# A change to a kernel

A Trainium2 kernel in raw Bass. Each change is traced through the code before it is run; then its result is given, and at the end why.

## The inputs

From the reference program:

~~~python
D_MODEL = 1024
BATCH = 1
SEQ = 256
DEPTH = 2
HEAD_DIM = 64
MOBA_HEADS = 8
MOBA_BLOCK = 256
MOBA_TOPK = 3
SB_HEADS = 8
MLA_HEADS = 8
MLA_Q_LORA = 256
MLA_KV_LORA = 128
MLA_NOPE = 64
MLA_ROPE = 32
MLA_V = 64
MLA_QK = MLA_NOPE + MLA_ROPE
ROPE_THETA = 500000.0
PARTIAL_ROT = HEAD_DIM // 4
Q_BLOCK = 128
D_FF = 2816
N_BRANCH = 3
BRANCH_W = 512
N_SUB = 3
EPS = 1e-6
MOBA_W = MOBA_HEADS * HEAD_DIM
SB_W = SB_HEADS * HEAD_DIM
SPLIT_1 = 3 * MOBA_W
SPLIT_2 = SPLIT_1 + 3 * SB_W
SPLIT_3 = SPLIT_2 + MLA_Q_LORA
SPLIT_4 = SPLIT_3 + MLA_KV_LORA
SPLIT_5 = SPLIT_4 + MLA_ROPE
N_IN = SPLIT_5 + N_BRANCH * D_MODEL
CHUNK = 64
N_MIXERS = 2
N_LAYERS_A = (DEPTH + 1) // 2
N_LAYERS_B = DEPTH // 2
A_HEADS = 8
A_HEAD_DIM = 64
A_V_DIM = 2 * A_HEAD_DIM
T5_BUCKETS = 32
T5_MAX_DIST = 1024
B_HEADS = 16
B_HEAD_DIM = D_MODEL // B_HEADS
LEFT_CHUNKS = 8
BAND = (LEFT_CHUNKS + 1) * CHUNK
MAX_REL = 256
N_EXPERTS = 16
N_GROUPS = 4
E_PER_GROUP = N_EXPERTS // N_GROUPS
TOPK_GROUPS = 1
def setup_inputs(seed=0):
    out = dict(first_inputs(seed))
    for name, value in second_inputs(seed + 1).items():
        if name != "x":
            out[name + "_2"] = value
    return out
def setup_inputs(seed=0):
    import zlib
    import numpy as np
    out = dict(_drawn_inputs(seed))
    spreads = {}
    factors = {'mla_q_norm': 3.23,
     'ada_b_2': 4.241,
     'norm_mix_g_2': 8.0,
     'norm_ffn_g_2': 3.979,
     't5_bias_2': 3.646,
     'a_q_gain_2': 8.0,
     'a_k_gain_2': 8.0,
     'a_lambda_2': 3.836,
     'a_subln_g_2': 8.0,
     'b_q_gain_2': 8.0,
     'b_k_gain_2': 8.0,
     'b_rel_bias_2': 8.0}
    for name, (base, spread) in spreads.items():
        noise = np.random.default_rng([zlib.crc32(name.encode()), seed]).standard_normal(out[name].shape)
        drawn = base * np.exp(spread * noise) if base else spread * noise
        out[name] = __import__('jax').numpy.asarray(drawn.astype(out[name].dtype))
    for name, factor in factors.items():
        out[name] = (out[name] * factor).astype(out[name].dtype)
    return out
~~~

## The kernel

This version passes the check below. Parts that the changes do not touch are left out, as marked.

~~~python
from contextlib import ExitStack
import math
import numpy as np
import concourse.bass as bass
from concourse import mybir
F32 = mybir.dt.float32
F32R = mybir.dt.float32r
ACT = mybir.ActivationFunctionType
ALU = mybir.AluOpType
AX = mybir.AxisListType.X
P = 128
S = 256
NT = S // P
D = 1024
KT = D // P
# ... lines 16 to 52 left out
SLOT_HEADS = 3 * NH
MIX_FILL = ([("J", j, half) for j in range(2, 6) for half in range(2)]
            + [("G", 2, 0, 0), ("G", 2, 0, 1), ("G", 2, 1, 0), ("G", 2, 1, 1), ("G", 0, 0, 0), ("G", 0, 0, 1),
               ("B", 2, 0), ("B", 2, 1), ("G", 0, 1, 0), ("G", 0, 1, 1), ("B", 0, 0), ("B", 0, 1),
               ("G", 1, 0, 0), ("G", 1, 0, 1), ("G", 1, 1, 0), ("G", 1, 1, 1), ("B", 1, 0), ("B", 1, 1)])
MIX_PRE = 8
MIX_CHUNKS = MIX_PRE + len(MIX_FILL)
MIX_HALVES = MIX_CHUNKS - 4
# ... lines 61 to 64 left out
def fill_blocks():
    blocks, of = [("J", 1)], []
    for what in MIX_FILL:
        key = what if what[0] == "B" else what[:-1]
        if key != blocks[-1]:
            blocks.append(key)
        of.append(len(blocks) - 1)
    return blocks, of
MIX_BLOCKS, FILL_BLOCK = fill_blocks()
def block_ends(s):
    return s == len(MIX_FILL) - 1 or FILL_BLOCK[s + 1] != FILL_BLOCK[s]
# ... lines 76 to 93 left out
class Heads:
# ... lines 95 to 98 left out
        for s, name, half in ((q_turns, "qT", 1), (k_turns, "kT", 1), (y_turns, "yT", 0)):
# ... lines 100 to 110 left out
    def counts(self):
        y = 2 if self.which == "a" else 0
        return dict(n=16, u=len(self.tr_at), th=4, tf=4 if y else 0, req=4 + y, src=4 + y, sq=4 + y, po=3, hu=9, fo=3,
# ... lines 114 to 124 left out
MAP_COUNTS = dict(n=16, u=len(MAP_TURNS), th=4, req=MAP_SUMS, src=MAP_SUMS, sq=MAP_SUMS, po=3, hu=9, fo=3, sc=16, mx=16,
# ... lines 126 to 143 left out
def make_plan():
    steps = []
    for l in range(DEPTH):
        steps += [("norm", 3 * l), ("ffn", 3 * l, FFN_BLOCKS, None), ("resid", 3 * l)]
        k = 3 * l + 1
        steps += [("norm", k), ("mixer", l), ("backT", "merged"), ("out", k), ("resid", k)]
# ... lines 150 to 154 left out
    kinds = ("n", "u", "th", "tf", "hid", "req", "src", "x", "sc", "pr", "ov", "st", "mg", "sq", "mx", "po", "hu", "fo")
    at = dict.fromkeys(kinds, 0)
    plan = []
    for step in steps:
        plan.append((step, dict(at)))
        kind = step[0]
        uses = {
            "norm": dict(u=4, th=4, tf=4, req=NT, src=2 * NT),
            "mixer": dict(n=MIX_CHUNKS, u=len(MIX_TR), th=8, tf=2, req=1, src=1, sc=24, mx=16, pr=24, ov=8, st=8, mg=4,
                          po=6, hu=MIX_HALVES, fo=len(MIX_BLOCKS)),
            "out": dict(n=4),
            "route": dict(u=1, th=1), "heads": (MAP_COUNTS if step[1] == "a" else BAND.counts()) if kind == "heads" else {},
            "backT": dict(u=4, th=4),
        }
        if kind == "ffn":
            nb = step[2]
            used = dict(n=3 * nb, u=nb, th=nb, hid=nb)
# ... lines 172 to 210 left out
def staging_slots(plan):
    used, slots = [0] * RING, []
    first = [b["n"] for step, b in plan if step[0] == "ffn" and step[3]]
    for n in range(plan[-1][1]["n"]):
        c = [n - n0 for n0 in first if 0 <= n - n0 < 3 * MOE_BLOCKS]
# ... lines 216 to 227 left out
def build(nc, wstream, ada_stream, c_in, xin, const_in, vec_in, bgate_in, lam_in, rbias_in, t5_in, rel_in, rw_in, out):
# ... lines 229 to 240 left out
    with ExitStack() as ctx:
# ... lines 242 to 253 left out
        hT_hi = sb("hT_hi", [P, KT, S], F32R)
        hT_lo = sb("hT_lo", [P, KT, S], F32R)
# ... lines 256 to 289 left out
        both = pair[:].rearrange("p a t c -> p a (t c)")
# ... lines 291 to 316 left out
        acc = ctx.enter_context(nc.psum_tensor("acc", [P, 4, 512], F32))
# ... lines 318 to 325 left out
        pe_used = sem("pe_used")
# ... lines 327 to 354 left out
        pre_out = sem("pre_out")
        rope_ready = sem("rope_ready")
        half_used = sem("half_used")
        fill_out = [sem("fill_out0"), sem("fill_out1")]
        e_ready = sem("e_ready")
        mg_ready = sem("mg_ready")
# ... lines 361 to 424 left out
        def _(sp):
# ... lines 426 to 439 left out
            def expert_chunk(n, n0):
# ... lines 441 to 444 left out
                elif n - n0 >= STAGES:
                    sp.wait_ge(pe_used, n0 + PARTS)
# ... lines 447 to 526 left out
        def _(pool):
# ... lines 528 to 546 left out
            for at, (step, b) in enumerate(plan):
# ... lines 548 to 555 left out
                elif kind == "mixer":
# ... lines 557 to 564 left out
        def _(act):
            ups = 0
            def hi(n, i=0, rounds=1):
                act.wait_ge(landed[slots[n][0]], 16 * (slots[n][1] + 1) + 16 * rounds * i)
                act.wait_ge(pe_used, n + 1 + STAGES * rounds * i)
                act.activation(w_hi[:, n % PARTS, :], stage[:, n % STAGES, :], ACT.Copy).then_inc(hi_ready, 1)
            def hi_half(n, h):
                if h == 0:
                    act.wait_ge(landed[slots[n][0]], 16 * (slots[n][1] + 1))
                    act.wait_ge(pe_used, n + 1)
# ... lines 575 to 616 left out
            def gated_square(b, k, t):
                if t:
                    act.wait_ge(pe_used, b["n"] + PARTS)
# ... lines 620 to 632 left out
            def ffn(b, nb, k):
# ... lines 634 to 644 left out
                def silu(g, i=0):
                    act.wait_ge(pe_used, n_b(g) + 1 + PARTS + STAGES * i)
# ... lines 647 to 651 left out
                def turn_hi(g, u, i=0):
                    act.wait_ge(tr_full, u + 1 + 2 * i)
                    if not isinstance(i, int) or g >= 1:
                        act.wait_ge(pe_used, n0 + 3 * g + 1 + 1 + PARTS + STAGES * i)
# ... lines 656 to 671 left out
                act.wait_ge(pe_used, n0 + 1 + PARTS)
# ... lines 673 to 724 left out
            def heads(b, hd):
                n0, m0, f0, per = b["n"], b["hu"], b["fo"], hd.maps
                windows = t5_in if hd.which == "a" else rel_in
                def half_done_at(c):
                    act.wait_ge(half_used, m0 + c - 5)
                def used(c):
                    act.wait_ge(pe_used, n0 + c + 1 + PARTS)
                def load_window(h):
                    act.dma_start(bias_in[:, h % 2, :], windows[h]).then_inc(bias_ld[h % 2], 16)
                def evac(j, banks):
                    act.activation(proj[:, :, 512 * j:512 * j + 512], banks, ACT.Copy).then_inc(pre_out, 1)
# ... lines 736 to 745 left out
                def evac_block(c, t):
                    j = {7: 1, 9: 3, 11: 5}[c]
                    used(c) if t else half_done_at(c)
                    act.activation(proj[:, t, 512 * j:512 * j + 512], acc[:, 1 + 2 * t, :], ACT.Copy).then_inc(fill_out[t], 1)
# ... lines 750 to 758 left out
                def y_high(half, r):
# ... lines 760 to 768 left out
                    act.activation(hT_hi[:, at:at + 2, :].rearrange("p a s -> p (a s)"), src, ACT.Copy).then_inc(th_ready, 1)
# ... lines 770 to 774 left out
                act.wait_ge(pre_out, b["po"] + 1)
# ... lines 776 to 780 left out
                act.wait_ge(pre_out, b["po"] + 2)
# ... lines 782 to 788 left out
                for s_ in range(hd.slots):
                    fills = hd.fills.get(s_, [])
                    early = hd.late != s_
# ... lines 792 to 794 left out
                    if early and s_ + 1 < hd.slots:
                        for a in range(per * (s_ + 1), per * (s_ + 2)):
                            weights(a)
                    for i in hd.squares[s_]:
                        if i < 4:
                            act.wait_ge(fill_out[1], f0 + i - 1)
# ... lines 801 to 804 left out
                    if not early:
# ... lines 806 to 815 left out
            def two_maps(b):
                n0, m0, f0 = b["n"], b["hu"], b["fo"]
                def used(c):
                    act.wait_ge(pe_used, n0 + c + 1 + PARTS)
                def load_window(h):
                    act.dma_start(bias_in[:, h % 2, :], t5_in[h]).then_inc(bias_ld[h % 2], 16)
                def evac(j, banks):
                    act.activation(proj[:, :, 512 * j:512 * j + 512], banks, ACT.Copy).then_inc(pre_out, 1)
                def square(i):
                    if i >= 2:
                        act.wait_ge(rs_req, b["req"] + i - 1)
                    if i < 4:
                        at, scale = 1024 * (i % 2) + 512 * (i // 2), HD ** -0.5
                        if i >= 2:
                            act.wait_ge(fill_out[1], f0 + i - 1)
# ... lines 831 to 835 left out
                def evac_block(c, t):
                    j = {7: 1, 9: 3, 11: 5}[c]
                    used(c) if t else act.wait_ge(half_used, m0 + c - 5)
                    act.activation(proj[:, t, 512 * j:512 * j + 512], acc[:, 1 + 2 * t, :], ACT.Copy).then_inc(fill_out[t], 1)
# ... lines 840 to 861 left out
                def y_high(half, r):
                    u, at = b["u"] + MAP_TR["yT", half, r], 4 * half + 2 * r
                    act.wait_ge(tr_free, u + 1 + 2)
                    act.activation(hT_hi[:, at:at + 2, :].rearrange("p a s -> p (a s)"), tf[:, r, :],
# ... lines 866 to 871 left out
                act.wait_ge(pre_out, b["po"] + 1)
# ... lines 873 to 877 left out
                act.wait_ge(pre_out, b["po"] + 2)
# ... lines 879 to 931 left out
            def mixer(b, l):
                n0, m0 = b["n"], b["hu"]
                c0 = 6 * 512
                def half_done_at(c):
                    act.wait_ge(half_used, m0 + c - 3)
                def used(c):
                    act.wait_ge(pe_used, n0 + c + 1 + PARTS)
                def evac(dst, src):
                    return act.activation(dst, src, ACT.Copy)
                def up_q(t, pair_):
                    v = pair_.rearrange("p a c -> p (a c)")
                    evac(proj[:, t, MQ:MQ + NH * QK_C], v[:, 0:NH * QK_C]).then_inc(pre_out, 1)
                def up_kv(t, pair_):
                    kv = pair_.rearrange("p a c -> p (a c)").rearrange("p (h e) -> p h e", h=NH)
                    evac(proj[:, t, MK:MK + NH * QK_C].rearrange("p (h e) -> p h e", h=NH)[:, :, 0:NOPE], kv[:, :, 0:NOPE])
                    evac(mv[:, t, :].rearrange("p (h e) -> p h e", h=NH), kv[:, :, NOPE:128]).then_inc(pre_out, 1)
                hi(n0 + 3)
                used(1)
                evac(proj[:, :, c0:PROJ_W], acc[:, 0:2, 0:PROJ_W - c0]).then_inc(pre_out, 1)
                act.wait_ge(pre_out, b["po"] + 1)
# ... lines 952 to 955 left out
                evac(proj[:, :, 0:512], acc[:, 2:4, :]).then_inc(pre_out, 1)
# ... lines 957 to 975 left out
                def evac_block(blk, c, t):
                    j = MIX_BLOCKS[blk][1]
                    used(c) if t else half_done_at(c)
                    evac(proj[:, t, 512 * j:512 * j + 512], acc[:, 2 + t, :]).then_inc(fill_out[t], 1)
# ... lines 980 to 998 left out
                def y_high(n, r):
                    if n == 1:
                        act.wait_ge(tr_free, b["u"] + MIX_TR["oT", 2 * NH // 2 + 2 * r + 1] + 1 + 2)
                        used(MIX_PRE + MIX_FILL.index(("B", 0, 1)))
                    else:
                        act.wait_ge(o_free, b["ov"] + (4 if n == 2 else 8))
                        used(MIX_PRE + MIX_FILL.index(("B", 2, 1)) if n == 0 else 5)
                    act.activation(split(yT_hi, r), mixed(n, r), ACT.Copy).then_inc(th_ready, 1)
                def sigmoid(blk):
                    n, half = MIX_BLOCKS[blk][1:]
                    i = MIX_GATES.index((n, half))
                    act.wait_ge(fill_out[1], b["fo"] + blk + 1)
# ... lines 1011 to 1021 left out
                for s_ in range(SLOT_HEADS):
                    c, blk = MIX_PRE + s_, FILL_BLOCK[s_]
                    kind_, ends = MIX_FILL[s_][0], block_ends(s_)
# ... lines 1025 to 1036 left out
                    if 0 < s_ < SLOT_HEADS - 2 and MIX_FILL[s_ - 1][0] == "G" and block_ends(s_ - 1):
# ... lines 1038 to 1058 left out
            for at, (step, b) in enumerate(plan):
                kind = step[0]
                if kind == "norm":
                    k = step[1]
                    chunks = k < 3 * DEPTH or (k - 3 * DEPTH) % 2 == 0
                    def high(r):
                        t, half = r // 2, r % 2
                        act.wait_ge(tf_ready, b["tf"] + r + 1)
                        act.activation(hT_hi[:, 4 * half:4 * half + 4, t * P:(t + 1) * P],
# ... lines 1068 to 1109 left out
                elif kind == "mixer":
                    mixer(b, step[1])
                elif kind == "backT":
                    take_hi(b, 4, hT_hi, True)
# ... lines 1114 to 1126 left out
        def _(dve):
# ... lines 1128 to 1155 left out
            def take_lo(b, rounds, dst_hi, dst_lo, cols=None, width=(512, 512, 512, 512)):
                def rest(r):
                    dve.wait_ge(th_ready, b["th"] + r + 1)
# ... lines 1159 to 1239 left out
            def ffn(b, k, nb):
                peeled, turns = block_order(nb)
                n0, g0, th0 = b["n"], b["hid"], b["th"]
# ... lines 1243 to 1298 left out
            def moe(b, k, l):
                n0, th0 = b["n"], b["th"]
# ... lines 1301 to 1320 left out
                def turned(p, j):
# ... lines 1322 to 1330 left out
                for p in range(PAIRS):
                    hidden(p, 0)
                    turned(p, 0)
                    hidden(p, 1)
                    extra(p)
                    turned(p, 1)
# ... lines 1337 to 1377 left out
            def heads(b, k, hd):
                n0, per = b["n"], hd.maps
                inv_at = {}
                def turned(*what):
# ... lines 1382 to 1400 left out
                def take_turn(name, half, r):
                    src = turned(name, half, r)
                    at = 4 * half + 2 * r
                    if name == "yT":
# ... lines 1405 to 1409 left out
                        dve.wait_ge(th_ready, b["th"] + i + 1)
                        dve.tensor_tensor(flat(hT_lo[:, at:at + 2, :]), src, flat(hT_hi[:, at:at + 2, :]).bitcast(F32),
# ... lines 1412 to 1418 left out
                def turn_weights(s_):
# ... lines 1420 to 1422 left out
                    dve.tensor_copy(probT[:, s_ % 2, :], turned("turn", s_)[:, 0:384]).then_inc(tr_free, 1)
# ... lines 1424 to 1476 left out
                for s_ in range(hd.slots):
                    early = hd.late != s_
                    if s_ >= 2:
                        emit(s_ - 2)
                    if early and s_ + 1 < hd.slots:
# ... lines 1482 to 1489 left out
                    if not early:
# ... lines 1491 to 1504 left out
            def two_maps(b):
                n0 = b["n"]
                def turned(*what):
# ... lines 1508 to 1529 left out
                def take_q(half, r):
                    at = 4 * half + 2 * r
                    src = turned("qT", half, r)
                    dve.tensor_scalar(flat(qk[:, at:at + 2, :]), src, col("a_q", 0), HD ** -0.5,
                                      ALU.mult, ALU.mult).then_inc(tr_free, 1)
                def take_k(half, r):
                    at = 8 + 4 * half + 2 * r
                    src = turned("kT", half, r)
                    dve.tensor_scalar(flat(qk[:, at:at + 2, :]), src, col("a_k", 0), None, ALU.mult).then_inc(tr_free, 1)
                def gain(half, r):
                    src = turned("yT", half, r)
                    dve.tensor_scalar(tf[:, r, :], src, col("subln", 0), 0.8, ALU.mult, ALU.mult).then_inc(tr_free, 1)
                def y_low(half, r):
                    at = 4 * half + 2 * r
                    dve.wait_ge(th_ready, b["th"] + 2 * half + r + 1)
                    dve.tensor_tensor(flat(hT_lo[:, at:at + 2, :]), tf[:, r, :], flat(hT_hi[:, at:at + 2, :]).bitcast(F32),
# ... lines 1546 to 1623 left out
            def mixer(b, l):
                n0, m0, f0 = b["n"], b["hu"], b["fo"]
# ... lines 1626 to 1634 left out
                dve.wait_ge(pre_out, b["po"] + 1)
# ... lines 1636 to 1651 left out
                dve.wait_ge(pre_out, b["po"] + 4)
# ... lines 1653 to 1659 left out
                dve.wait_ge(pre_out, b["po"] + 6)
# ... lines 1661 to 1672 left out
                def rope_p(t):
# ... lines 1674 to 1679 left out
                    dve.wait_ge(fill_out[t], f0 + 1)
# ... lines 1681 to 1720 left out
                def y_low(n, r):
                    i = 2 + 2 * BRANCHES.index(n) + r
                    dve.wait_ge(th_ready, b["th"] + i + 1)
                    dve.tensor_tensor(split(yT_lo, r), mixed(n, r), split(yT_hi, r).bitcast(F32),
                                      ALU.subtract).then_inc(y_ready, 1)
                def take_block(s_, t):
                    kind_, n, half = MIX_BLOCKS[FILL_BLOCK[s_]]
                    blk, c = FILL_BLOCK[s_], MIX_PRE + s_
                    dve.wait_ge(pe_used, n0 + c + 1 + PARTS) if t else dve.wait_ge(half_used, m0 + c - 3)
                    i = MIX_GATES.index((n, half))
                    cols = slice(512 * half, 512 * half + 512)
                    z = (tok if n == 2 else z_mix)[:, t, cols]
                    if kind_ == "G":
                        dve.wait_ge(bg_in[i % 2], 16 * (3 * l + i // 2 + 1))
                        dve.tensor_tensor(z, acc[:, 2 + t, :], tf[:, i % 2, :], ALU.add).then_inc(fill_out[t], 1)
                        return
                    dve.wait_ge(e_ready, len(MIX_GATES) * l + i + 1)
                    dve.tensor_tensor(z, z, acc[:, 2 + t, :], ALU.mult).then_inc(fill_out[t], 1)
                    if n != 2:
                        dve.wait_ge(fill_out[t], f0 + blk + 1)
                        ins = dve.tensor_tensor(tok[:, t, cols], tok[:, t, cols], z, ALU.add)
                        if n == 1:
                            ins.then_inc(mg_ready, 1)
                        else:
                            own(ins)
                def enter(s_):
                    if s_ < NH:
                        soft_max_in(b, s_, cst("causal"), QK_C ** -0.5)
                    elif s_ < 2 * NH:
                        soft_max_in(b, s_, cst("causal"), HD ** -0.5)
                    else:
                        take_z(s_)
                enter(0)
                for s_ in range(SLOT_HEADS):
                    mine = MIX_FILL[s_][0] != "J" and block_ends(s_)
                    if s_ + 1 < SLOT_HEADS:
# ... lines 1757 to 1762 stand in the diff
                        rope_p(s_)
                        if s_ == 1:
# ... lines 1765 to 1771 stand in the diff
                    for what in SLOT_TURNS.get(s_, []):
                        at = 2 * what[1] + (8 if what[0] == "sT" else 0)
                        copy_turn(what, flat(qk[:, at:at + 2, :]))
                    if s_ and s_ % 2 == 0:
                        emit(s_ // 2 - 1)
                    if s_ < 2 * NH:
                        turn_weights(s_)
                    if s_ + 1 < 2 * NH:
                        divide(s_ + 1)
                    if 2 * NH <= s_ + 1 < SLOT_HEADS:
                        add_soft(s_ + 1)
                    if 2 * NH <= s_ < SLOT_HEADS - 1:
                        argument(s_)
                    if s_ == SLOT_HEADS - 1:
                        emit(s_ // 2)
                        for what in SLOT_SPLITS[SLOT_HEADS]:
                            y_low(*what)
                    if mine:
                        take_block(s_, 1)
                lo(n0 + MIX_PRE + SLOT_HEADS + 1)
                for s_ in range(SLOT_HEADS, len(MIX_FILL)):
                    for t in range(NT):
                        take_block(s_, t)
                    lo(n0 + MIX_CHUNKS + s_ - SLOT_HEADS)
            def residual(k, b, t, after=None):
# ... lines 1797 to 1800 left out
                for h in range(2):
# ... lines 1802 to 1808 left out
                    else:
                        dve.wait_ge(pe_used, b["n"] + PARTS)
# ... lines 1811 to 1826 left out
            for at, (step, b) in enumerate(plan):
                kind = step[0]
                if kind == "norm":
# ... lines 1830 to 1840 left out
                    def rest(r):
                        t, half = r // 2, r % 2
                        at = (slice(None), slice(4 * half, 4 * half + 4), slice(t * P, (t + 1) * P))
                        dve.wait_ge(th_ready, b["th"] + r + 1)
                        dve.tensor_tensor(hT_lo[at], tf[:, (b["tf"] + r) % 2, :].rearrange("p (c s) -> p c s", c=4),
                                          hT_hi[at].bitcast(F32), ALU.subtract).then_inc(tr_free, 1)
# ... lines 1847 to 1903 left out
                elif kind == "mixer":
                    mixer(b, step[1])
                elif kind == "backT":
                    take_lo(b, 4, hT_hi, hT_lo)
# ... lines 1908 to 1966 left out
        def _(pe):
# ... lines 1968 to 1973 left out
            def chunk_wait(n, i=0, rounds=1):
                pe.wait_ge(chunk_ready, n + 1 + STAGES * rounds * i)
# ... lines 1976 to 1989 left out
            def first_columns(b, dst, width=512):
                for t in range(NT):
                    for part in range(2):
                        r, n = 2 * t + part, b["n"] + part
                        s = n % PARTS
                        if t == 0:
                            chunk_wait(n)
                        pe.wait_ge(th_ready, b["th"] - 3 + r)
                        for k in range(4):
                            lhs = hT_hi[:, 4 * part + k, t * P:(t + 1) * P]
                            for w in (w_hi, w_lo):
                                pe.matmul(dst(t), lhs, w[:, s, k * 512:k * 512 + width], start=r % 2 == 0 and k == 0 and w is w_hi,
                                          stop=False, skip_group_check=True)
                        pe.wait_ge(tr_free, b["u"] - 1 + r)
                        for k in range(4):
                            ins = pe.matmul(dst(t), hT_lo[:, 4 * part + k, t * P:(t + 1) * P],
                                            w_hi[:, s, k * 512:k * 512 + width], start=False, stop=r % 2 == 1 and k == 3,
                                            skip_group_check=True)
                        if t:
                            ins.then_inc(pe_used, 1)
                        if t == 0:
                            norm_round(b["u"] - 4, b["tf"] - 4, 2 + part, b["src"] - 4)
            def columns(n, dst, k0, kts, first, last, width=512, src=(hT_hi, hT_lo), i=0, pitch=512, ready=None,
                        only=range(NT)):
                chunk_wait(n, i)
                s = n % PARTS
                for t in only:
                    if ready:
                        ready(t)
                    for k in range(kts):
                        c = slice(k * pitch, k * pitch + width)
                        lhs = [v[:, k0 + k, t * P:(t + 1) * P] for v in src]
                        ins = mm3(dst(t), lhs[0], lhs[1], w_hi[:, s, c], w_lo[:, s, c], first and k == 0, last and k == kts - 1)
                if t:
                    ins.then_inc(pe_used, 1)
            def last_rows(n, t, lhs):
                s = n % PARTS
                for h in range(2):
                    for k in range(2):
                        l_hi, l_lo = lhs(k, t)
# ... lines 2030 to 2034 left out
            def row_part(n, t, ks, lhs, last):
                s = n % PARTS
                for k in ks:
                    l_hi, l_lo = lhs(k, t)
                    for h in range(2):
                        c = slice(k * D + h * 512, k * D + (h + 1) * 512)
                        ins = mm3(acc[:, 2 * t + h, :], l_hi, l_lo, w_hi[:, s, c], w_lo[:, s, c], False, last and k == 1)
                return ins
            def rows(n, lhs, first, last, i=0, rounds=1):
                chunk_wait(n, i, rounds)
                s = n % PARTS
                for t in range(NT):
                    for k in range(2):
                        l_hi, l_lo = lhs(k, t)
                        for h in range(2):
                            c = slice(k * D + h * 512, k * D + (h + 1) * 512)
                            ins = mm3(acc[:, 2 * t + h, :], l_hi, l_lo, w_hi[:, s, c], w_lo[:, s, c],
                                      first and k == 0, last and k == 1)
                    if last and t == 0:
                        ins.then_inc(half_done, 1)
                ins.then_inc(pe_used, 1)
            def merged(r):
                return [tok[:, t, (2 * r + k) * P:(2 * r + k + 1) * P] for k in range(2) for t in range(NT)]
            def high_rows(n, lhs, turned):
                pe.wait_ge(th_ready, turned)
                chunk_wait(n)
                s = n % PARTS
                for t in range(NT):
                    for k in range(2):
                        for h in range(2):
                            c = slice(k * D + h * 512, k * D + (h + 1) * 512)
                            for w in (w_hi, w_lo):
                                pe.matmul(acc[:, 2 * t + h, :], lhs(k, t)[0], w[:, s, c], start=k == 0 and w is w_hi, stop=False,
                                          skip_group_check=True)
            def low_rows(n, lhs):
                s = n % PARTS
                for t in range(NT):
                    for k in range(2):
                        for h in range(2):
                            c = slice(k * D + h * 512, k * D + (h + 1) * 512)
                            ins = pe.matmul(acc[:, 2 * t + h, :], lhs(k, t)[1], w_hi[:, s, c], start=False, stop=False,
                                            skip_group_check=True)
                ins.then_inc(pe_used, 1)
            def turn(u, srcs, i=0, per=0, scaled=None):
                if scaled is None:
                    pe.wait_ge(tr_free, u + 1 + per * i)
                else:
                    pe.wait_ge(tf_ready, scaled)
                for j, src in enumerate(srcs):
                    rows_ = src.shape[-1]
                    ins = pe.transpose(tr[0:rows_, u % 2, j * P:(j + 1) * P], src, ident)
                ins.then_inc(tr_full, 1)
            def ffn(b, nb, k=None):
# ... lines 2088 to 2097 left out
                def down(n, g, first=False, last=False, i=0):
                    pe.wait_ge(tr_free, hidden_turn(b["u"], g) + 1 + 2 + 2 * i)
                    rows(n, lambda k, t: tuple(v[:, (2 * k + t) * P:(2 * k + t + 1) * P] for v in (hid_hi, hid_lo)),
                         first, last, i)
# ... lines 2102 to 2122 left out
                def of(hi_part, lo_part):
                    return lambda k, t: tuple(v[:, (2 * k + t) * P:(2 * k + t + 1) * P] for v in (hi_part, lo_part))
                prev, last = n0 + 3 * g + 1, n0 + 3 * g + 2
                pe.wait_ge(tr_free, hidden_turn(b["u"], g - 1) + 1 + 2)
                chunk_wait(prev)
                row_part(prev, 0, (0,), of(hid_hi, hid_lo), False)
                turn_hidden(g)
                row_part(prev, 0, (1,), of(hid_hi, hid_lo), False)
                pe.wait_ge(tr_free, hidden_turn(b["u"], g) + 1 + 2)
                chunk_wait(last)
                last_rows(last, 0, of(end_hi, end_lo))
                row_part(prev, 1, (0, 1), of(hid_hi, hid_lo), False).then_inc(pe_used, 1)
                row_part(last, 1, (0, 1), of(end_hi, end_lo), True).then_inc(pe_used, 1)
            def moe(b, l):
# ... lines 2137 to 2218 left out
                def scatter(p, h):
                    taken(("y", p, h))
                    for t in range(NT):
                        lhs = pickT[:, p // 2 % 2, p % 2, t * P:(t + 1) * P]
                        ins = small_mm(acc[:, 2 * t + h, :], lhs, y_parts[h][0][:], p == 0, False)
                        if p == PAIRS - 1 and h == 0 and t == 0:
                            ins.then_inc(chunk_ready, 1)
                        ins = small_mm(acc[:, 2 * t + h, :], lhs, y_parts[h][1][:], False, p == PAIRS - 1)
# ... lines 2227 to 2230 left out
                pe.nop().then_inc(pe_used, 3 * MOE_BLOCKS)
# ... lines 2232 to 2249 left out
            def moe_dense(b):
# ... lines 2251 to 2253 left out
                def up(p, j, e, i):
# ... lines 2255 to 2257 left out
                    for half in range(2):
# ... lines 2259 to 2261 left out
                        for t in range(NT):
                            for k in range(4):
                                for part in (hT_hi, hT_lo):
                                    lhs = part[:, 4 * half + k, t * P:(t + 1) * P].bitcast(F32)
                                    ins = small_mm(gu[:, t, :], lhs, expert_part(n, n0, e, k),
                                                   half == 0 and k == 0 and part is hT_hi,
                                                   half == 1 and k == 3 and part is hT_lo)
# ... lines 2269 to 2272 left out
                def down(p, i, last):
                    pe.wait_ge(tr_free, u0 + 4 * p + 3 + 1 + 2 + 4 * i)
                    for h in range(2):
# ... lines 2276 to 2278 left out
                        for e in range(2):
                            for t in range(NT):
                                for k in range(4):
                                    ins = small_mm(acc[:, 2 * t + h, :], hid_e[e][:, k, t * P:(t + 1) * P],
                                                   expert_part(n, n0, e, k),
                                                   isinstance(i, int) and p == 0 and e == 0 and k == 0,
                                                   last and e == 1 and k == 3)
                                if last and h == 1 and e == 1 and t == 0:
                                    ins.then_inc(half_done, 1)
                    ins.then_inc(whole_done if last else chunk_ready, 1 if last else PER_PAIR)
                def expert_pair(p, i=0, last=False):
# ... lines 2290 to 2293 left out
                    down(p, i, last)
                pe.nop().then_inc(pe_used, 3 * MOE_BLOCKS)
                for p in range(PAIRS):
                    expert_pair(p, last=p == PAIRS - 1)
                pe.wait_ge(whole_done, moe_first.index(n0) + 1)
                pe.nop().then_inc(chunk_ready, PER_PAIR)
            def small_mm(dst, lhs, rhs, start=True, stop=True):
                return pe.matmul(dst, lhs, rhs, start=start, stop=stop, skip_group_check=True)
            def heads(b, hd):
                n0, f0, per = b["n"], b["fo"], hd.maps
# ... lines 2304 to 2308 left out
                def half(c, t, dst, k0, first, last):
                    n = n0 + c
                    if t == 0:
                        chunk_wait(n)
                    for k in range(4):
                        cols = slice(k * 512, (k + 1) * 512)
                        lhs = [v[:, k0 + k, t * P:(t + 1) * P] for v in (hT_hi, hT_lo)]
                        ins = mm3(dst, *lhs, w_hi[:, n % PARTS, cols], w_lo[:, n % PARTS, cols], first and k == 0, last and k == 3)
                    return ins
# ... lines 2318 to 2327 left out
                def fill(c, t):
                    dst = acc[:, 1 + 2 * t, :]
                    if c == 12:
                        if t == 0:
                            copied("yT", 0, 1)
                        pe.wait_ge(fill_out[t], f0 + 3)
                        ins = half(c, t, dst, 0, True, False)
                    else:
                        part = c % 2
                        if part == 0:
                            pe.wait_ge(fill_out[t], f0 + (c - 6) // 2)
                        ins = half(c, t, dst, 4 * part, part == 0, part == 1)
                    ins.then_inc(pe_used if t else half_used, 1)
# ... lines 2341 to 2362 left out
                def out(s_):
# ... lines 2364 to 2368 left out
                    if s_ == 0:
                        pe.wait_ge(pre_out, b["po"] + 3)
                    elif s_ == hd.slots // 2:
                        pe.wait_ge(fill_out[1], f0 + 3)
# ... lines 2373 to 2378 left out
                pe.wait_ge(pre_out, b["po"] + 1)
# ... lines 2380 to 2385 left out
                pe.wait_ge(pre_out, b["po"] + 3)
                scores_for(0)
                for s_ in range(hd.slots):
                    early = hd.late != s_
                    halves = hd.fills.get(s_, [])
                    cut = (len(halves) + 1) // 2
                    if early:
                        scores_for(s_ + 1)
                    for c, t in halves[:cut]:
                        fill(c, t)
                    for what in hd.turns[s_]:
                        take_turn(*what)
                    if not early:
                        scores_for(s_ + 1)
                    turn_weights(s_)
                    for c, t in halves[cut:]:
                        fill(c, t)
                    if s_:
                        out(s_ - 1)
                last = hd.slots - 1
                out(last)
                pe.wait_ge(o_free, b["ov"] + last)
                half(13, 0, acc[:, 0, :], 0, True, False).then_inc(half_used, 1)
                take_turn("yT", 1, 0)
                take_turn("yT", 1, 1)
                half(13, 1, acc[:, 2, :], 0, True, False).then_inc(pe_used, 1)
                copied("yT", 1, 1)
                half(14, 0, acc[:, 1, :], 4, False, True).then_inc(half_used, 1)
                half(14, 1, acc[:, 3, :], 4, False, True).then_inc(pe_used, 1)
                half(15, 0, acc[:, 0, :], 4, False, True).then_inc(half_done, 1)
                half(15, 1, acc[:, 2, :], 4, False, True).then_inc(pe_used, 1)
            def two_maps(b):
                n0, f0 = b["n"], b["fo"]
# ... lines 2419 to 2422 left out
                def part(c, t, dst, k0, ks, first, last):
                    n = n0 + c
                    chunk_wait(n)
                    for k in ks:
                        cols = slice(k * 512, (k + 1) * 512)
                        lhs = [v[:, k0 + k, t * P:(t + 1) * P] for v in (hT_hi, hT_lo)]
                        ins = mm3(dst, *lhs, w_hi[:, n % PARTS, cols], w_lo[:, n % PARTS, cols], first and k == 0, last and k == 3)
                    return ins
                def fill(c, t):
                    dst = acc[:, 1 + 2 * t, :]
                    if c == 12:
                        if t == 0:
                            pe.wait_ge(map_split, 2)
                        pe.wait_ge(fill_out[t], f0 + 3)
                        ins = part(c, t, dst, 0, range(4), True, False)
                    else:
                        if c % 2 == 0:
                            pe.wait_ge(fill_out[t], f0 + (c - 6) // 2)
                        ins = part(c, t, dst, 4 * (c % 2), range(4), c % 2 == 0, c % 2 == 1)
                    ins.then_inc(pe_used if t else half_used, 1)
# ... lines 2443 to 2463 left out
                def out(s_):
# ... lines 2465 to 2469 left out
                    if s_ == MAPS // 2:
                        pe.wait_ge(fill_out[1], f0 + 3)
# ... lines 2472 to 2477 left out
                pe.wait_ge(pre_out, b["po"] + 1)
# ... lines 2479 to 2486 left out
                pe.wait_ge(pre_out, b["po"] + 3)
                fill(6, 0)
                scores(1)
                fill(6, 1)
                turn_weights(0)
                fill(7, 0)
                scores(2)
                fill(7, 1)
                fill(8, 0)
                turn_weights(1)
                fill(8, 1)
                out(0)
                scores(3)
                fill(9, 0)
                turn_weights(2)
                fill(9, 1)
                out(1)
                fill(10, 0)
# ... lines 2505 to 2507 left out
                fill(10, 1)
# ... lines 2509 to 2512 left out
                fill(11, 0)
                scores(5)
                fill(11, 1)
# ... lines 2516 to 2525 left out
                fill(12, 0)
                turn_weights(7)
                fill(12, 1)
                out(6)
                out(7)
                take_turn("yT", 1, 0)
                pe.wait_ge(o_free, b["ov"] + MAPS - 1)
                part(13, 0, acc[:, 0, :], 0, range(4), True, False).then_inc(half_used, 1)
                pe.wait_ge(o_free, b["ov"] + MAPS)
                part(13, 1, acc[:, 2, :], 0, range(4), True, False).then_inc(pe_used, 1)
                take_turn("yT", 1, 1)
                pe.wait_ge(map_split, 3)
                for t in range(NT):
                    part(14, t, acc[:, 1 + 2 * t, :], 4, range(2), False, False)
                pe.wait_ge(map_split, 4)
                part(14, 0, acc[:, 1, :], 4, range(2, 4), False, True).then_inc(half_used, 1)
                part(14, 1, acc[:, 3, :], 4, range(2, 4), False, True).then_inc(pe_used, 1)
                part(15, 0, acc[:, 0, :], 4, range(4), False, True).then_inc(half_done, 1)
                part(15, 1, acc[:, 2, :], 4, range(4), False, True).then_inc(pe_used, 1)
            def mixer(b, l):
                n0, f0, o0 = b["n"], b["fo"], b["ov"]
                c0 = 6 * 512
                def u_of(*what):
# ... lines 2549 to 2555 stand in the diff
                    for k in range(4):
# ... lines 2557 to 2563 stand in the diff
                        for k in range(2):
                            cols = slice(k * 768 + o, k * 768 + o + w)
                            ins = mm3(pair_[:, o // 512, 0:w], yT_hi[:, k, t * P:(t + 1) * P], yT_lo[:, k, t * P:(t + 1) * P],
                                      w_hi[:, n % PARTS, cols], w_lo[:, n % PARTS, cols], k == 0, k == 1)
                    ins.then_inc(pe_used if t else half_used, 1)
                def up_kv(t, pair_):
                    n = n0 + 5
                    for h in range(2):
                        cols = slice(h * 512, h * 512 + 512)
                        ins = mm3(pair_[:, h, :], yT_hi[:, 2, t * P:(t + 1) * P], yT_lo[:, 2, t * P:(t + 1) * P],
                                  w_hi[:, n % PARTS, cols], w_lo[:, n % PARTS, cols], True, True)
                    ins.then_inc(pe_used if t else half_used, 1)
                def m_turns(r0):
                    for r in range(r0, r0 + 2):
                        at = (MQ if r < 4 else MK) + QK_C * 2 * (r % 4)
                        turn(u_of("mT", r), [proj[:, t, at + QK_C * j:at + QK_C * (j + 1)] for j in range(2) for t in range(NT)])
                first_columns(b, lambda t: acc[:, t, 0:PROJ_W - c0], PROJ_W - c0)
                columns(n0 + 2, lambda t: acc[:, 2 + t, :], 0, 4, True, False)
                pe.wait_ge(src_ready, b["src"] + 1)
                turn(u_of("cT", 0), [proj[:, t, c0 + k * P:c0 + (k + 1) * P] for k in range(2) for t in range(NT)])
                turn(u_of("cT", 1), [proj[:, t, c0 + QL:c0 + QL + P] for t in range(NT)])
                columns(n0 + 3, lambda t: acc[:, 2 + t, :], 4, 4, False, True)
                copied("cT", 1)
# ... lines 2587 to 2602 stand in the diff
                m_turns(4)
                m_turns(6)
                def fill(s_, t):
                    what, blk = MIX_FILL[s_], FILL_BLOCK[s_]
                    dst = acc[:, 2 + t, :]
                    if what[0] == "B":
                        pe.wait_ge(fill_out[t], f0 + blk)
                        half(MIX_PRE + s_, t, dst, 0, True, True, (yT_hi, yT_lo))
                    else:
                        part = what[-1]
                        if part == 0:
                            pe.wait_ge(fill_out[t], f0 + blk)
                        half(MIX_PRE + s_, t, dst, 4 * part, part == 0, part == 1)
                def scores(s_):
                    bank = gu[:, s_ % 2, :]
                    if s_ >= 2:
                        pe.wait_ge(m_ready, b["mx"] + s_ - 1)
                    elif s_ == 0:
                        pe.wait_ge(pre_out, b["po"] + 6)
                        copied("mT", 7)
# ... lines 2623 to 2660 left out
                def out_pair(d):
# ... lines 2662 to 2671 left out
                    if d % 4 == 0 and d:
                        pe.wait_ge(fill_out[1], f0 + (2 if d < NH else 5))
# ... lines 2674 to 2680 left out
                def slot_turn(what):
# ... lines 2682 to 2685 left out
                    else:
                        pe.wait_ge(fill_out[1], f0 + 4)
                        at = 1536 + 2 * r * P
                    turn(u_of(*what), [proj[:, t, at + k * P:at + (k + 1) * P] for k in range(2) for t in range(NT)])
                scores(0)
                for s_ in range(SLOT_HEADS - 1):
                    if s_ + 1 < NH:
                        scores(s_ + 1)
                    elif s_ % 2:
                        score_pair(s_ + 1)
                    if s_ in (14, 18):
                        pe.wait_ge(y_ready, 6 * l + (2 if s_ == 14 else 4))
                    fill(s_, 0)
                    for what in SLOT_TURNS.get(s_, []):
                        slot_turn(what)
                    if s_ and s_ % 2 == 0:
                        out_pair(s_ // 2 - 1)
                    turn_weights(s_) if s_ < 2 * NH else suffix(s_)
                    fill(s_, 1)
                last = SLOT_HEADS - 1
                suffix(last)
                fill(last, 0)
                out_pair(last // 2)
# ... lines 2709 to 2716 stand in the diff
                kind = step[0]
                if kind == "norm":
                    for r in range(3 if step[1] == 0 else 2 if step[1] < 3 * DEPTH or (step[1] - 3 * DEPTH) % 2 == 0 else 4):
                        norm_round(b["u"], b["tf"], r, b["src"])
                elif kind == "ffn" and not step[3]:
                    ffn(b, step[2], step[1])
                elif kind == "ffn":
                    l = (step[1] - 3 * DEPTH) // 2
                    pe.wait_ge(count_ready, l + 1)
                    most = pe.value_load(fullest_i[0:1, 0:1], min_val=0, max_val=S)
                    with pe.If(most <= SLOTS):
                        moe(b, l)
                    with pe.Else():
                        moe_dense(b)
                        pe.wait_ge(tr_full, b["u"] + MOE_BLOCKS)
                        pe.nop().then_inc(tr_full, MOE_TURNS - MOE_BLOCKS)
# ... lines 2733 to 2749 stand in the diff
                    rows(b["n"] + 1, of(1), False, False)
                    for t in range(NT):
                        for c in range(2, 4):
                            if t == 0:
                                pe.wait_ge(tr_free, b["u"] + c - 1)
                                chunk_wait(b["n"] + c)
                            if t == 0 and c == 3:
                                last_rows(b["n"] + c, t, of(c))
                                continue
                            ins = row_part(b["n"] + c, t, (0, 1), of(c), c == 3)
                            if t:
                                ins.then_inc(pe_used, 1)
                elif kind == "route":
                    pe.wait_ge(rw_ready, 1)
                    for t in range(NT):
                        for k in range(KT):
                            if k % 4 == 0:
                                pe.wait_ge(tr_free, b["u"] - 4 + 2 * t + k // 4 + 1 + 2)
                            e, cols = slice(k * EXP, (k + 1) * EXP), slice(t * P, (t + 1) * P)
                            ins = mm3(gu[0:EXP, 1, cols], rw_hi[:, e], rw_lo[:, e], hT_hi[:, k, cols], hT_lo[:, k, cols],
                                      k == 0, k == KT - 1)
                    ins.then_inc(logits_made, 1)
                    pe.wait_ge(th_ready, b["th"] + 1)
# ... lines 2773 to 2776 left out
                    for j in range(8):
# ... lines 2778 to 2780 left out
                        for c in range(4):
                            src = (hT_hi, hT_lo)[part][:, 4 * half + c, t * P:(t + 1) * P].bitcast(F32)
# ... lines 2783 to 2788 left out
                    for dst, terms in ((0, ((before, s0),)), (EXP, ((before, s1), (ones, s0))),
                                       (2 * EXP, ((ones, s0), (ones, s1)))):
                        for j, (lhs, rhs) in enumerate(terms):
                            ins = small_mm(bank[:, dst:dst + EXP], lhs, rhs, j == 0, j == len(terms) - 1)
# ... lines 2793 to 2825 left out
def weight_stream(a):
# ... lines 2827 to 2851 left out
        for half in range(2):
            add(tiles(m[512 * half:512 * half + 512], 4, width), 512)
    for l in range(DEPTH):
# ... lines 2855 to 2866 left out
        for what in MIX_FILL:
# ... lines 2868 to 2912 left out
    for name, src in (("a_q", "a_q_gain_2"), ("a_k", "a_k_gain_2"), ("b_q", "b_q_gain_2"), ("b_k", "b_k_gain_2")):
# ... lines 2914 to 2936 left out
~~~

## The check

Each version is built for the chip and then run in the instruction-level simulator with its race detector on. The run must end, and the outputs must be finite and agree with the reference within bounds. A version can fail by a data race, a semaphore race, a deadlock, NaN or inf, wrong values, a read of memory that it has not written, or a refusal by the build. The simulator fills memory that was never written with NaN and refuses most reads of bytes that still belong to an earlier tile.

## Change 1, to the kernel above

~~~diff
--- before.py
+++ after.py
@@ -1757,6 +1757,9 @@
                         enter(s_ + 1)
                     if s_ == 0:
                         divide(0)
+                    early = mine and MIX_FILL[s_] == ("B", 0, 1)
+                    if early:
+                        take_block(s_, 0)
                     if s_ < SLOT_HEADS - 1:
                         lo(n0 + MIX_PRE + s_ + 2)
                     if s_ < NT:
@@ -1765,7 +1768,7 @@
                             dve.nop().then_inc(rope_ready, 1)
                     if s_ == SLOT_HEADS - 1:
                         argument(s_)
-                    if mine:
+                    if mine and not early:
                         take_block(s_, 0)
                     for what in SLOT_SPLITS.get(s_, []):
                         y_low(*what)
@@ -2549,7 +2552,7 @@
                     return b["u"] + MIX_TR[what]
                 def copied(*what):
                     pe.wait_ge(tr_free, u_of(*what) + 1 + 2)
-                def half(c, t, dst, k0, first, last, src=(hT_hi, hT_lo)):
+                def half(c, t, dst, k0, first, last, src=(hT_hi, hT_lo), done=1):
                     n = n0 + c
                     if t == 0:
                         chunk_wait(n)
@@ -2557,7 +2560,8 @@
                         cols = slice(k * 512, (k + 1) * 512)
                         ins = mm3(dst, *(v[:, k0 + k, t * P:(t + 1) * P] for v in src), w_hi[:, n % PARTS, cols],
                                   w_lo[:, n % PARTS, cols], first and k == 0, last and k == 3)
-                    ins.then_inc(pe_used if t else half_used, 1)
+                    if done:
+                        ins.then_inc(pe_used if t else half_used, done)
                 def up_q(t, pair_):
                     n = n0 + 4
                     for o, w in ((0, 512), (512, 256)):
@@ -2587,16 +2591,16 @@
                 chunk_wait(n0 + 4)
                 up_q(0, acc[:, 0:2, :])
                 up_q(1, gu)
-                chunk_wait(n0 + 5)
+                pe.wait_ge(pre_out, b["po"] + 2)
+                half(6, 0, acc[:, 2, :], 0, True, False, done=0)
                 pe.wait_ge(pre_out, b["po"] + 3)
                 up_kv(0, acc[:, 0:2, :])
                 pe.wait_ge(pre_out, b["po"] + 4)
                 up_kv(1, gu)
-                half(6, 0, acc[:, 2, :], 0, True, False)
                 half(6, 1, acc[:, 3, :], 0, True, False)
                 pe.wait_ge(rope_ready, 3 * l + 1)
                 m_turns(0)
-                half(7, 0, acc[:, 2, :], 4, False, True)
+                half(7, 0, acc[:, 2, :], 4, False, True, done=2)
                 m_turns(2)
                 half(7, 1, acc[:, 3, :], 4, False, True)
                 pe.wait_ge(rope_ready, 3 * l + 2)
@@ -2709,8 +2713,9 @@
                 fill(last, 1)
                 pe.wait_ge(y_ready, 6 * l + 6)
                 for s_ in range(SLOT_HEADS, len(MIX_FILL)):
-                    for t in range(NT):
+                    for t in range(NT if s_ < len(MIX_FILL) - 1 else 1):
                         fill(s_, t)
+                return lambda: fill(len(MIX_FILL) - 1, 1)
             pe.nop().then_inc(pe_used, PARTS)
             pe.wait_ge(ld, 16 * N_LD)
             for step, b in plan:
@@ -2733,17 +2738,19 @@
                 elif kind == "heads":
                     two_maps(b) if step[1] == "a" else heads(b, BAND)
                 elif kind == "mixer":
-                    mixer(b, step[1])
+                    last_fill = mixer(b, step[1])
                 elif kind == "backT":
-                    pe.wait_ge(mg_ready, b["mg"])
+                    pe.wait_ge(mg_ready, b["mg"] - 2)
                     for r in range(2):
                         turn(b["u"] + r, merged(r))
+                    last_fill()
                 elif kind == "out":
                     def of(c):
                         return lambda k, t: tuple(v[:, 2 * c + k, t * P:(t + 1) * P] for v in (hT_hi, hT_lo))
                     high_rows(b["n"], of(0), b["th"] - 3)
                     pe.wait_ge(tr_free, b["u"] - 1)
                     low_rows(b["n"], of(0))
+                    pe.wait_ge(mg_ready, b["mg"])
                     for r in range(2, 4):
                         turn(b["u"] - 4 + r, merged(r))
                     pe.wait_ge(tr_free, b["u"])
~~~

### Trace

1. The hunks, in order.
- DVE mixer loop, two hunks: `take_block(s_, 0)` moves ahead of `lo(...)` for the slot holding `("B", 0, 1)`. Touches PSUM `acc[:, 2]`, `z_mix`, `tok`, `fill_out[0]`, `half_used`, `e_ready`.
- PE `half`: new argument `done`, the increment size, 0 meaning none. Touches `half_used` and `pe_used`.
- PE preamble: `half(6, 0)` moves ahead of both `up_kv` calls with `done=0`, behind a `pre_out` wait; `half(7, 0)` gets `done=2`; the explicit `chunk_wait(n0 + 5)` goes.
- PE mixer tail: the last fill with t=1 is returned as a lambda.
- PE plan loop: `last_fill` is stored. `backT` waits for `b["mg"] - 2` instead of `b["mg"]`, does two turns, then calls `last_fill()`. In `out`, the full `mg_ready` wait comes after `high_rows` and `low_rows`.

2. Constants. `MIX_FILL` has 8 J entries and 18 more, so 26 in all. With `SLOT_HEADS = 3 * NH` and eight heads, `SLOT_HEADS` is 24. `("B",0,1)` is index 19, `("B",1,0)` is 24 and `("B",1,1)` is 25. `MIX_CHUNKS` is 34 and `MIX_HALVES` is 30.

3. The early take at s_=19. It waits for `half_used >= m0 + 24` (c = 27). Can PE be blocked on something DVE does later? PE at slot 19 runs `score_pair(20)` and then `fill(19, 0)`. DVE has already run `enter(20)`, which consumes that score, just ahead of the early take. Chunk n0+27 was split by `lo` at s_=17. The `y_ready` wait for branch 0 belongs to slot 18. `fill_out[0]` still advances in block order, since `take_block(18, 0)` is earlier on the same queue. No cycle shows in the printed lines, and `lo(n0 + 29)` shares no operand with the take.

4. `half_used` counts. Before: c=4 gives 1, c=5 gives 2, c=6 gives 3, c=7 gives 4. After: `up_q(0)` gives 1, `half(6,0)` nothing, `up_kv(0)` 2, `half(7,0)` 4. A consumer of `up_kv(0)` waiting for 2 is therefore not released by chunk 6. Block J1 is taken by `half_done_at(7)`, which is m0+4 and is met only at the end of `half(7, 0)`. The total stays 30. A `wait_ge` for 3 would merely be met later. `pe_used` order is unchanged, because t=1 halves keep their order: `up_q(1)`, `up_kv(1)`, `half(6,1)`, `half(7,1)`.

5. PSUM for the early `half(6, 0)`. It writes `acc[:, 2, :]`. The previous reader is `evac(proj[:, :, 0:512], acc[:, 2:4, :]).then_inc(pre_out, 1)`, the second `pre_out` increment after the `c0` one. The new `pre_out >= po + 2` wait orders it. `up_kv` writes `acc[:, 0:2]` and `gu`, which are other banks. The Trainium skill's PSUM page says `first_mm` clears one bank's bits over the written quadrants, so the open group in bank 2 survives and `half(7, 0)` continues it.

6. The removed `chunk_wait(n0 + 5)`. `half(6, 0)` has t=0, so it runs `chunk_wait(n0 + 6)`, i.e. `chunk_ready >= n0 + 7`. With in-order increments that covers chunk 5. Could chunk 6 be prepared only after `up_kv` is evacuated, closing a cycle? That depends on where ACT calls `hi(n0+6)` and DVE `lo(n0+6)`; those preamble lines are left out, so the question stays open as a residual deadlock risk.

7. The deferred last fill. At `backT`, `b["mg"]` is base+4. The n=1 takes increment `mg_ready` in the order (24,0), (24,1), (25,0), (25,1). So `b["mg"] - 2` means block 24 is merged for both t, columns 0:512 of `tok`. `merged(0)` and `merged(1)` read columns 0:256 and 256:512. DVE's remaining writes are `tok[:, t, 512:1024]`, which are disjoint. Those turns are safe.

8. Does `last_fill` lose an operand? `fill(25, 1)` reads `yT_hi` and `yT_lo`, while `backT` overwrites `hT_hi` and `hT_lo`; the last G fill reading hT is index 23, ahead of the turns on PE. DVE's `take_block(25, 1)` waits for `pe_used >= n0 + 34 + PARTS`, supplied by `last_fill`. PE issues it after two turns whose `tr_free` needs only the mixer's earlier turns to be consumed. No cycle appears. The lambda's closure belongs to the immediately preceding mixer, since `backT` follows the mixer in the plan.

9. Now `out`. `high_rows(b["n"], of(0), b["th"] - 3)` writes all four banks `acc[:, 2 * t + h, :]` with `start=k == 0 and w is w_hi`. For t=1 these are banks 2 and 3. DVE reads bank 2 in `take_block(25, 0)` and bank 3 in `take_block(25, 1)`, through `dve.tensor_tensor(z, z, acc[:, 2 + t, :], ALU.mult)`. What now makes PE wait for those reads?
Before the change, `pe.wait_ge(mg_ready, b["mg"])` in `backT` did, because the counted adds follow the multiplies. Now that wait stands after `low_rows`.

10. The remaining waits before `high_rows` writes, one by one, the two turns' `tr_free` of step 8 apart.
- `mg_ready >= b["mg"] - 2`: met by block 24 alone.
- `fill_out[1] >= f0 + blk` inside `last_fill`: satisfied by block 24's take.
- `th_ready >= b["th"] - 3`: with four `backT` rounds this is the first round, ACT's copy of turn 0. That turn was issued before `last_fill`. ACT's printed work for it depends on PE's turn, not on DVE's last take.
- `chunk_wait(n0 + 34)`: DVE's tail runs `take_block(24, 0)`, `take_block(24, 1)`, `lo(n0 + 34)`, then `take_block(25, 0)`, `take_block(25, 1)`, `lo(n0 + 35)`. The required `lo` is the first one, ahead of both block 25 reads.

11. The next guard is `tr_free >= b["u"] - 1`, needing turn 0 consumed by DVE's `take_lo`, which sits after the mixer on DVE's queue. It would order the reads, but it stands after `high_rows` and protects only `low_rows`. PE program order places `last_fill` before `high_rows`, yet that orders PE with itself, not with DVE's read of its result. So DVE's read of bank 3 and PE's overwrite of bank 3 have no path between them. Bank 2 has the same gap.

12. Could timing hide it? `high_rows` does t=0 (banks 0 and 1) first, so the bank 3 overwrite comes some matmuls later and DVE may usually be finished. That is duration, not a wait. The Trainium skill's PSUM page says such access must be guarded by semaphore per bank and quadrant, and that two engines on one bank at once raise `PSUM_COLLISION`. The body of `take_hi` is left out; a hidden ACT wait there, such as one on DVE's final merge, would close the gap, and nothing printed indicates one.

13. Weighing. The half-count rewrite, bank 2's early start and the partial merge wait all hold. The preamble's chunk 6 order is an unseen risk of deadlock. The printed fault is `high_rows` overwriting `acc[:, 2:4]` without any wait covering `take_block(25, 0)` and `take_block(25, 1)`. It is a missing edge on every schedule, though values may survive. The forecast is a data race in PSUM between the tensor engine and the vector engine.

Verdict before the run: it fails with a data race (chance of passing: 14 in 100).

### Result

The version failed with a data race.

~~~text
PsumBankConflict: PSUM bank conflict (core 0): PE WRITE(acc) and the earlier DVE READ(acc) both use PSUM bank 2, partitions 0-31, and nothing orders them: the earlier instruction is DVE instruction #495 and engine PE is only synchronized with DVE instructions through #494.
Prior Instruction I-4556 : DVE TensorTensor wait:S[e_ready]>=6 out=[dt.float32@z_mix_set+512:[[2048, 128], [1, 512]]] in=[dt.float32@z_mix_set+512:[[2048, 128], [1, 512]], dt.float32@acc_set+1024:[[2048, 128], [1, 512]]] op=AluOpType.mult  update:S[fill_out0]++1
Current Instruction I-9588 :  PE Matmult out=[dt.float32@acc_set+1024:[[2048, 128], [1, 512]]] in=[dt.float32r@w_hi_set+2048:[[6144, 128], [1, 512]], dt.float32r@hT_hi_set+128:[[2048, 128], [1, 128]]] start_tensor_calc=True stop_tensor_calc=False tile_size=(128, 128) tile_position=(0, 0) 
~~~

## Trying a fix

Steps 9 to 11 found it. DVE #495, the `e_ready>=6` multiply, is `take_block(25, 0)`; I-9588, with `hT_hi_set+128`, is the t=1 start in `high_rows`, bank 2. PE's sync stops at #494. Both `fill_out` semaphores at `b["fo"]` supply both missing edges.

~~~diff
--- before.py
+++ after.py
@@ -2059,9 +2059,12 @@
             def merged(r):
                 return [tok[:, t, (2 * r + k) * P:(2 * r + k + 1) * P] for k in range(2) for t in range(NT)]
-            def high_rows(n, lhs, turned):
+            def high_rows(n, lhs, turned, filled):
                 pe.wait_ge(th_ready, turned)
                 chunk_wait(n)
                 s = n % PARTS
                 for t in range(NT):
+                    if t:
+                        for half_bank in range(2):
+                            pe.wait_ge(fill_out[half_bank], filled)
                     for k in range(2):
                         for h in range(2):
@@ -2748,5 +2751,5 @@
                     def of(c):
                         return lambda k, t: tuple(v[:, 2 * c + k, t * P:(t + 1) * P] for v in (hT_hi, hT_lo))
-                    high_rows(b["n"], of(0), b["th"] - 3)
+                    high_rows(b["n"], of(0), b["th"] - 3, b["fo"])
                     pe.wait_ge(tr_free, b["u"] - 1)
                     low_rows(b["n"], of(0))
~~~

At `out`, `b["fo"]` already counts the mixer's `len(MIX_BLOCKS)`, so the waits need the last block's multiply for both t. Each increment sits on the multiply that reads the bank. `last_fill` is issued earlier, so DVE can reach them. Banks 0 and 1 keep their early start. Risks are a left-out caller of `high_rows` and a second race hidden behind this one, perhaps in the next layer; both look small. Chance of passing: 87 in 100.

The patched version passed the check.

The run confirms that waiting for both `fill_out` semaphores at `b["fo"]` before t=1 ends the race and adds no deadlock; the patched version was not run on a chip. The patch cures the fault. It gives up only the overlap of the t=1 matmuls with block 25's multiplies and with the merge between them; the last merge may still overlap. Bank 2 also waits for bank 3's read, slightly more than it needs. The two waits could also stand before the `high_rows` call, where t=0 would lose its early start.

## Why change 1 failed

The deciding rule is on the Trainium skill's PSUM page: two engines on one bank and quadrant must be guarded by a semaphore, else the accesses can collide, which raises an error and can give wrong data. Before the change, the full `mg_ready` wait in `backT` supplied that guard, because all four n=1 merges follow the multiplies that read the banks.

A run on the chip could go wrong whenever the two accesses meet, or whenever the write lands before the read (not run).

The trace in hindsight. The forecast was right. Steps 9 to 11 decided it and hold: the moved `mg_ready` wait, the enumeration of what PE still waits on, and `lo(n0 + 34)` standing ahead of block 25. Step 12 left `take_hi` unseen as a possible hidden edge; the message settles that none covered the read. Step 6 left the chunk 6 order open as a deadlock risk, resting on left-out lines; the patched version keeps those lines and ended its run, so the simulator found no deadlock there. The trace named bank 3 first and bank 2 as the same gap; the message reports bank 2.

To carry over. When a wait on a late result is weakened or moved down so work can start early, list what else that wait ordered, here the vector engine's reads of PSUM banks that the next accumulation restarts, and see that some wait still covers the last such read.
